# A change to a kernel

A Trainium2 kernel in raw Bass. Each change is traced through the code before it is run; then its result is given, and at the end why.

## The inputs

From the reference program:

~~~python
D_MODEL = 2048
BATCH = 1
SEQ = 256
DEPTH = 1
NUM_MIXERS = 2
EPS = 1e-6
ATT_HEAD_DIM = 64
ATT_Q_HEADS = D_MODEL // ATT_HEAD_DIM
ATT_KV_HEADS = ATT_Q_HEADS // 8
ATT_GROUP = ATT_Q_HEADS // ATT_KV_HEADS
WINDOW = 128
ATT_BLOCK = WINDOW
ROPE_THETA = 10000.0
QKV_WIDTH = (ATT_Q_HEADS + 2 * ATT_KV_HEADS) * ATT_HEAD_DIM
SSM_D_INNER = 2 * D_MODEL
SSM_HEAD_DIM = 64
SSM_HEADS = SSM_D_INNER // SSM_HEAD_DIM
SSM_GROUPS = 8
SSM_HEADS_PER_GROUP = SSM_HEADS // SSM_GROUPS
SSM_STATE = 128
SSM_CONV = 4
SSM_CHUNK = 256
SSM_CONV_DIM = SSM_D_INNER + 2 * SSM_GROUPS * SSM_STATE
SSM_IN_WIDTH = SSM_D_INNER + SSM_CONV_DIM + SSM_HEADS
SSM_NORM_GROUP = SSM_D_INNER // SSM_GROUPS
D_FF = -(-(8 * D_MODEL) // (3 * 256)) * 256
N_ATTN_LAYERS = (DEPTH + NUM_MIXERS - 1) // NUM_MIXERS
N_SSM_LAYERS = DEPTH // NUM_MIXERS
N_MEM = 256
GLA_HEADS = 4
GLA_DV = D_MODEL // 2
GLA_DK = GLA_DV // 2
GLA_HK = GLA_DK // GLA_HEADS
GLA_HV = GLA_DV // GLA_HEADS
GLA_GATE_RANK = 16
def setup_inputs(seed=0):
    out = dict(first_inputs(seed))
    for name, value in second_inputs(seed + 1).items():
        if name != "x":
            out[name + "_2"] = value
    return out
def setup_inputs(seed=0):
    import zlib
    import numpy as np
    out = dict(_drawn_inputs(seed))
    spreads = {}
    factors = {'mixer_norm': 8.0,
     'ffn_norm': 4.322,
     'attn_q_norm': 8.0,
     'attn_k_norm': 8.0,
     'attn_sinks': 6.657,
     'g_mix_2': 3.804,
     'b_a_2': 4.585,
     'g_gla_2': 8.0,
     'pool_scale_2': 6.435,
     'g_cross_2': 8.0,
     'g_mem_2': 8.0,
     'g_ffn_2': 17.067,
     'conv_b_2': 17.382,
     'g_final_2': 7.991}
    for name, (base, spread) in spreads.items():
        noise = np.random.default_rng([zlib.crc32(name.encode()), seed]).standard_normal(out[name].shape)
        drawn = base * np.exp(spread * noise) if base else spread * noise
        out[name] = jnp.asarray(drawn.astype(out[name].dtype))
    for name, factor in factors.items():
        out[name] = (out[name] * factor).astype(out[name].dtype)
    return out
~~~

## The kernel

This version passes the check below. Parts that the changes do not touch are left out, as marked.

~~~python
from collections import namedtuple
import numpy as np
import concourse.bass as bass
from concourse import mybir
from concourse.alu_op_type import AluOpType as ALU
F = mybir.dt.float32
FR = mybir.dt.float32r
I32 = mybir.dt.int32
BF = mybir.dt.bfloat16
ACT = mybir.ActivationFunctionType
AX = mybir.AxisListType
P = 128
# ... lines 13 to 16 left out
NRAW, NSPL, LA = 5, 4, 3
# ... lines 18 to 37 left out
Unit = namedtuple("Unit", "weight k col kind x xk banks begin end acc")
def weight_units():
    units = []
    def columns(w, col, kind, x, banks, ks=range(0, 16, 2)):
        for k in ks:
            units.append(Unit(w, k, col, kind, x, k, banks, k == ks[0], k == ks[-1], 0))
    def four(w, x, banks, k0=0, k1=16, tail=4):
        for a, k in two_first(k0, k1, tail):
            units.append(Unit(w, k, a * 512, "rows", x, k - k0, banks[a], k == k0, k == k1 - 2, a))
# ... lines 47 to 62 left out
    for n in range(4):
        columns("w_in_2", 4112 + n * 512, "rows", "A", (6, 7))
        columns("w_in_2", 6160 + n * 512, "rows", "A", (0, 1))
        columns("w_branch_2", n * 512, "rows", "C", (6, 7), range(0, 8, 2))
        columns("w_branch_2", n * 512, "rows", "C", (0, 1), range(8, 16, 2))
    for n in range(4):
        columns("w_out_2", n * 512, "rows", "B", ((6, 7), (0, 1))[n % 2])
    for n in range(4):
        columns("w_ckv_2", n * 512, "feature", "C", ((6, 7, 2, 3), (4, 5, 0, 1))[n % 2])
    for n in range(4):
        columns("w_cq_2", n * 512, "feature", "A", ((6, 7, 2, 3), (4, 5, 0, 1))[n % 2])
    for n in range(4):
        columns("w_ckv_2", 2048 + n * 512, "rows", "C", ((6, 7), (4, 5))[n % 2])
    four("w_co_2", "A", ((6, 7), (4, 5), (2, 3), (0, 1)))
    ffn("w_up_2", 0, "w_up_2", D_FF, "w_down_2", "C", (6, 7, 2, 3), (4, 5, 0, 1))
# ... lines 78 to 99 left out
SUBS = [(0, [0, 1, 2, 3]), (1, [0, 1]), (1, [2, 3]), (0, [4, 5, 6, 7]), (1, [4, 5]), (1, [6, 7])]
# ... lines 101 to 103 left out
ATTEND = {attend_slot(n): n for n in range(24)}
CHUNKS = [[(base + 96 * (ch // 4) + 16 * (ch % 4), ch) for ch in range(11)] for base in (U_F1, U_F2)]
def later(table, n):
    return {u + n: v for u, v in table.items()}
# ... lines 108 to 111 left out
class Chain:
    def __init__(self, engine, sem):
        self.engine, self.sem, self.n = engine, sem, 0
    def mark(self, inst):
        inst.then_inc(self.sem, 1)
        self.n += 1
        return self.n
    def wait(self):
        self.engine.wait_ge(self.sem, self.n)
class Region:
    def __init__(self, nc, offset, size):
        self.nc, self.offset, self.size, self.used = nc, offset, size, 0
    def new(self, used=0):
        self.used = used
    def take(self, name, shape, dt=F):
        n = 2 if dt == BF else 4
        for k in shape[1:]:
            n *= k
        t = self.nc.alloc_sbuf_tensor_at(name, shape, dt, offset=self.offset + self.used)
        self.used += (n + 31) // 32 * 32
        assert self.used <= self.size, (name, self.used, self.size)
        return t
# ... lines 134 to 140 stand in the diff
    gqc gs gqk ge gexp gx gp gsel gB gv sr go gsq gms grt og ogt ogh ogx sg m1 mg mT mxh mx2
    cc cs ckq csc cmx cexp cpn cpt cpT vm cpv oxh ox
    fsq fy fms frt frs yd ya"""
Sems = namedtuple("Sems", SEMAPHORES.split())
def build(nc, d):
    s = Sems(*[nc.alloc_semaphore("s_" + name) for name in SEMAPHORES.split()])
    raw_sem = [s.raw0, s.raw1, s.raw2, s.raw3, s.raw4]
    base = (nc.sbuf_base + 63) // 64 * 64
    whole = Region(nc, base, nc.sbuf_usable_end // 32 * 32 - base)
    raw = whole.take("raw", [P, NRAW, 2, 512])
    whi = whole.take("whi", [P, NSPL, 2, 512], FR)
    wlo = whole.take("wlo", [P, NSPL, 2, 512], FR)
    x = whole.take("x", [P, 2, D])
    space, X = {}, {}
    for n in "ABC":
        space[n] = Region(nc, whole.offset + whole.used, 32768)
        X[n] = whole.take(f"X{n}", [P, 16, 2, 256], FR)
    spk = whole.take("spk", [P, NPACK])
    rows = whole.take("rows", [P, NROWS])
    ones = whole.take("ones", [P, P])
    stats = whole.take("stats", [P, 96])
    wideX = whole.take("wideX", [P, 256])
    wideM = whole.take("wideM", [P, 256])
    diag = whole.take("diag", [P, 2, P])
    junk = whole.take("junk", [P, 512])
    M = Region(nc, whole.offset + whole.used, whole.size - whole.used)
    ps = nc.alloc_psum_tensor("ps", [P, 8, 512], F)
    def par(name):
        a, b = PACK[name]
        return spk[:, a:b]
# ... lines 171 to 180 stand in the diff
    pT = [M.take(f"pT{i}", [P, 512]) for i in range(NPT)]
    posi = M.take("posi", [P, 2], I32)
    posf = M.take("posf", [P, 2])
    angs = M.take("angs", [P, 2, 2, 32])
    kint = M.take("kint", [P, 2, 2, 32], I32)
    kflt = M.take("kflt", [P, 2, 2, 32])
    sc = M.take("sc", [P, 2, 2, 32])
    sm = M.take("sm", [P, 160])
    minus = M.take("minus", [P, 64])
    identb = M.take("identb", [P, P], BF)
    maskb = [M.take(f"maskb{i}", [P, 512], BF) for i in range(2)]
    M.new()
    ft, fu, fs = {}, {}, {}
    for e, width in ((0, 256), (1, 258)):
        M.new()
        ft[e] = [M.take(f"ft{e}{i}", [P, 4, 256]) for i in range(2)]
        fu[e] = [M.take(f"fu{e}{i}", [P, 4, width]) for i in range(2)]
        fs[e] = M.take(f"fs{e}", [P, 4, 256])
    B = space["B"]
# ... lines 200 to 222 left out
    mask = M.take("mask", [P, 8, P], I32)
# ... lines 224 to 233 left out
    space["A"].new(16384)
    mem = space["A"].take("mem", [P, 2, D])
# ... lines 236 to 244 left out
    space["A"].new()
    gf = space["A"].take("gf", [P, D])
    y = space["A"].take("y", [P, 2, D])
# ... lines 248 to 259 left out
    Q = {16 + 8 * c: c for c in range(4)}
    FEED = {}
    for (n, c), (u, bank) in FEEDS.items():
# ... lines 263 to 276 left out
    def final_columns(c):
        return slice(c * 512, (c + 1) * 512)
    def sync():
# ... lines 280 to 302 left out
        for u in range(3, U_END):
            if u == U_IN - 20:
                sp.dma_start(wa[:, :, :], d["w_in_2"][:, 3072:3088].rearrange("(k p) n -> p k n", p=P)).then_inc(s.wa, 16)
            if u == U_IN + 6:
# ... lines 307 to 311 left out
                sp.dma_start(mask[:, :, :], d["masks"]).then_inc(s.masks, 16)
# ... lines 313 to 324 left out
        sp.wait_ge(s.out, 64)
    def tensor():
        pe = nc.tensor
        def four(bank, c0, items, sem):
            for i, src in enumerate(items):
                t = pe.transpose(ps[:, bank, c0 + i * P:c0 + (i + 1) * P], src, ident)
            t.then_inc(sem, 1)
        def rows_unit(u, w):
            i = u % NSPL
            for j in range(2):
                for t in range(2):
                    o = ps[:, w.banks[t], :]
                    xh = X[w.x][:, w.xk + j, 0, t * P:(t + 1) * P]
                    xl = X[w.x][:, w.xk + j, 1, t * P:(t + 1) * P]
                    pe.matmul(o, xh, whi[:, i, j, :], start=w.begin and j == 0, stop=False)
                    pe.matmul(o, xh, wlo[:, i, j, :], start=False, stop=False)
                    end = pe.matmul(o, xl, whi[:, i, j, :], start=False, stop=w.end and j == 1)
            end.then_inc(s.unit, 1)
        def feature_unit(u, w):
# ... lines 344 to 353 stand in the diff
            src = mem if n == 3 else x
            if n == 0:
                pe.wait_ge((s.x0, s.x1, s.x2, s.x3)[c], 16)
                if c == 0:
                    pe.wait_ge(s.pack, 16)
            elif n == 3:
                pe.wait_ge(s.mem, 16)
            else:
                pe.wait_ge(s.res, FEED_RES[n] + c + 1)
            if (n, c) in FEED_PRIOR:
                pe.wait_ge(s.xlo, 2 * FEED_AT[FEED_PRIOR[n, c]] + 2)
            if (n, c) == (1, 1):
                pe.wait_ge(s.bx, 24)
            if (n, c) == (3, 0):
                pe.wait_ge(s.mx2, 8)
            if (n, c) == (3, 1):
                pe.wait_ge(s.ogx, 4)
            if (n, c) == (4, 2):
                pe.wait_ge(s.wide, 3)
            for h in range(2):
                four(bank + h, 0, [src[:, t, (4 * c + 2 * h + j) * P:(4 * c + 2 * h + j + 1) * P]
# ... lines 375 to 387 left out
            m.then_inc(s.wd, 1)
        def keys():
            pe.wait_ge(s.krope, 1)
            pe.wait_ge(s.xlo, 2 * FEED_AT[0, 2] + 2)
            four(4, 0, [kraw[:, t, i * P:(i + 1) * P] for t in range(2) for i in range(2)], s.ktr)
        def queries(c):
            pe.wait_ge(s.qrope, c + 1)
            for t in range(2):
                four((2, 0)[c % 2] + t, 0, [qraw[c % 2][:, t, i * P:(i + 1) * P] for i in range(4)], s.qtr)
        def scores(n):
            c, i = divmod(n, 6)
            qb, heads = SUBS[i]
            nk, b = 128 * (qb + 1), 4 + n % 2
            if i == 0:
                pe.wait_ge(s.qT, c + 1)
            if n == 0:
                pe.wait_ge(s.kT, 1)
                pe.wait_ge(s.mask, 1)
            if n >= 2:
# ... lines 407 to 414 stand in the diff
            if n:
                pe.wait_ge(s.pT, n)
            else:
                pe.wait_ge(s.xlo, 2 * FEED_AT[0, 3] + 2)
            four(6, 0, [sS[n % NS][:, m * P:(m + 1) * P] for m in range(4)], s.ptr)
        def values(n):
            c, i = divmod(n, 6)
            qb, heads = SUBS[i]
            pe.wait_ge(s.pT, n + 1)
            if n:
                pe.wait_ge(s.bx, n)
            for m, h in enumerate(heads):
                for kb in range(qb + 1):
                    e = pe.matmul(ps[64 * (h % 2):64 * (h % 2) + 64, 7, (m // 2) * P:(m // 2 + 1) * P],
                                  vt[:, kb, c * 64:c * 64 + 64],
                                  pT[n % NPT][:, (m * (qb + 1) + kb) * P:(m * (qb + 1) + kb + 1) * P],
                                  start=kb == 0, stop=kb == qb)
            e.then_inc(s.pv, 1)
        def gates_narrow():
            pe.wait_ge(s.wal, 1)
            pe.wait_ge(s.xlo, 2 * FEED_AT[2, 3] + 2)
            for k in range(16):
                pe.matmul(ps[0:16, 3, :], wah[:, k, :], X["A"][:, k, :, :], start=k == 0, stop=False)
                e = pe.matmul(ps[0:16, 3, 0:256], wal[:, k, :], X["A"][:, k, 0, :], start=False, stop=k == 15)
            e.then_inc(s.gn, 1)
        def gates_wide():
            pe.wait_ge(s.wa2, 16)
            pe.wait_ge(s.ba, 16)
            pe.wait_ge(s.aT, 1)
            pe.wait_ge(s.wide, 2)
            for t in range(2):
                e = pe.matmul(ps[:, 2 + t, :], aT[0:17, t * P:(t + 1) * P], wa2[:, :], start=True, stop=True)
            e.then_inc(s.gz, 1)
        def pool_means(c):
            if c == 0:
# ... lines 450 to 454 left out
            for i in range(4):
                f = 4 * c + i
                o = ps[:, 2 + i // 2, (i % 2) * 256:(i % 2) * 256 + 256]
                for half, lo, hi in ((0, 0, P), (1, P, 2 * P), (0, P, P + POOLS[-1])):
                    e = pe.matmul(o[:, lo:hi], pt[:, half, f * P:(f + 1) * P], poolM[:, half, f // 2, lo:hi],
                                  start=lo == half * P, stop=hi != 2 * P)
# ... lines 461 to 473 left out
        def decays():
# ... lines 475 to 477 left out
            for h in range(4):
                o = ps[:, 2 + h // 2, (h % 2) * 256:(h % 2) * 256 + 256]
                for half in range(2):
                    e = pe.matmul(o[:, half * P:], ls[:, half, h * P:(h + 1) * P], tri[:, half, half * P:],
                                  start=half == 0, stop=half == 1)
                if h % 2 == 1:
                    e.then_inc(s.cum, 1)
        def products(n):
            L = STEPS[n]
# ... lines 487 to 504 left out
        def gla_values(c):
# ... lines 506 to 509 left out
            for t in range(2):
                for i in range(2):
# ... lines 512 to 514 left out
                    for n, (l, half) in enumerate(terms):
                        e = pe.matmul(o, l, gv[:, half, h * 256:(h + 1) * 256], start=n == 0, stop=n == len(terms) - 1)
# ... lines 517 to 560 left out
        def operand(u, w):
# ... lines 562 to 564 left out
            elif U_WO <= u < U_F1 and w.acc == 0:
                pe.wait_ge(s.bx, 6 * (w.k // 4) + (6 if w.k % 4 else 3))
# ... lines 567 to 588 left out
        def banks_clear(u, w):
            if 16 <= u < U_WO:
                c = u // 8 - 1
                if c == 1:
                    pe.wait_ge(s.kv, 1)
                else:
                    pe.wait_ge(s.qT, c - 1)
            elif w.weight == "attn_w_o":
                if w.acc < 2:
                    pe.wait_ge(s.qT, 3 + w.acc)
# ... lines 599 to 671 left out
        q_turn, p_turn, p_values = later(Q, 4), later(ATTEND, 2), later(ATTEND, 3)
        wide_at, level_at = later(ROOT, 2), later(LEVEL, 1)
        gla_turn_at, merge_at, c_turn_at = later(GLA, 3), later(MERGE, 25), later(CSC, 2)
        for u, w in enumerate(UNITS):
# ... lines 676 to 683 left out
            if u in ATTEND:
                scores(ATTEND[u])
            if u in p_turn:
                chances(p_turn[u])
            if u in p_values:
                values(p_values[u])
# ... lines 690 to 714 left out
            if w.begin:
# ... lines 716 to 721 left out
    def scalar():
        act = nc.scalar
        def high(u):
# ... lines 725 to 727 left out
            act.copy(whi[:, u % NSPL, :, :], raw[:, u % NRAW, :, :]).then_inc(s.hi, 1)
# ... lines 729 to 737 left out
        def squares(n, c):
            src = mem if n == 3 else x
            ss = stat(n)[0]
            for t in range(2):
                if FEED_AT[n, c] or t:
                    act.wait_ge(s.sq, 2 * FEED_AT[n, c] + t)
                act.activation(junk[:, :], src[:, t, c * 512:(c + 1) * 512], ACT.Square,
                               accum_out=ss[:, t * 4 + c:t * 4 + c + 1]).then_inc(s.sq, 1)
        def root(n):
            ms = stat(n)[1]
            act.wait_ge(s.rms, n + 1)
            act.activation(ms, ms, ACT.Sqrt).then_inc(s.rrt, 1)
        def broadcast(n):
            act.wait_ge(s.wd, n)
            act.copy((wideM if n == 3 else wideX)[:, :], ps[:, ROOTS[n][1], 0:256]).then_inc(s.wide, 1)
        def kv_rows():
            act.wait_ge(s.unit, 8)
            act.wait_ge(s.rs, 1)
            for t in range(2):
                r = stat(0)[2][:, t:t + 1]
                act.activation(kraw[:, t, :], ps[:, t, 0:256], ACT.Identity, scale=r)
                e = act.activation(vt[:, t, :], ps[:, t, 256:512], ACT.Identity, scale=r)
            e.then_inc(s.kv, 1)
# ... lines 761 to 771 stand in the diff
            for t in range(2):
                e = act.activation(qraw[c % 2][:, t, :], ps[:, (2, 0)[c % 2] + t, :], ACT.Identity,
                                   scale=stat(0)[2][:, t:t + 1])
            e.then_inc(s.qe, 1)
            if c:
                act.wait_ge(s.qrope, c)
            else:
                act.wait_ge(s.krope, 1)
            act.wait_ge(s.qe, c + 1)
            act.activation(qtmp[:, :, :], qraw[c % 2][:, :, :], ACT.Square).then_inc(s.qsq, 1)
        def query_root(c):
            ms = sm[:, (c % 2) * 16:(c % 2) * 16 + 16]
            act.wait_ge(s.qms, c + 1)
            act.activation(ms, ms, ACT.Sqrt).then_inc(s.qrt, 1)
# ... lines 786 to 794 stand in the diff
            qb, heads = SUBS[i]
            nh, nk = len(heads), 128 * (qb + 1)
            o = sS[n % NS][:, :].rearrange("p (h k) -> p h k", k=nk)
            v = ps[:, 4 + n % 2, :].rearrange("p (h k) -> p h k", k=nk)
            at = 40 + 12 * (n % 8)
            mx, dn, es = (sm[:, at + 4 * j:at + 4 * j + nh] for j in range(3))
            q = (c % 2) * 16 + qb * 8 + heads[0]
            act.wait_ge(s.mx, n + 1)
            act.activation(es, es, ACT.Exp)
            for m in range(nh):
                e = act.activation(o[:, m, :], v[:, m, :], ACT.Exp, scale=sm[:, q + m:q + m + 1], bias=mx[:, m:m + 1],
                                   accum_out=dn[:, m:m + 1])
            e.then_inc(s.exp, 1)
        def chances(n):
            act.wait_ge(s.ptr, n + 1)
            act.copy(pT[n % NPT][:, :], ps[:, 6, :]).then_inc(s.pT, 1)
        def values(n):
            c, i = divmod(n, 6)
            qb, heads = SUBS[i]
            k0, nk = 4 * c + heads[0] // 2, len(heads) // 2
            act.wait_ge(s.pv, n + 1)
            act.copy(X["B"][:, k0:k0 + nk, 0, qb * P:(qb + 1) * P],
                     ps[:, 7, 0:nk * P].rearrange("p (k q) -> p k q", q=P)).then_inc(s.bxh, 1)
        def tile_copy(u, e, ch, which, f):
            w = UNITS[u - 1 - f]
            if f == 0:
                act.wait_ge(s.unit, u)
            act.activation(ft[e][which][:, f, :], ps[:, w.banks[f], 256:512], ACT.Copy).then_inc(s.fc, 1)
        def tile_conv(e, ch, which, f):
            n = which * NF + ch * 4 + f
            act.wait_ge(s.fu, tile(e, ch, which, f) + 1)
            act.activation(ft[e][which][:, f, :], fu[e][which][:, f, 2:258], ACT.Identity,
                           scale=gain("conv_w_2", 3 * n + 2), bias=gain("conv_b_2", n)).then_inc(s.fw, 1)
        def tile_silu(e, ch, f):
            if e == 0:
                act.wait_ge(s.fu, tile(e, ch, 0, f) + 1)
                v = fu[e][0][:, f, :]
            else:
                act.wait_ge(s.fv, tile(0, ch, 0, f) + 1)
                v = ft[e][0][:, f, :]
            act.activation(fs[e][:, f, :], v, ACT.Silu).then_inc(s.silu, 1)
        def tile_high(e, ch, f):
            act.wait_ge(s.fm, (e * 11 + ch) * 4 + f + 1)
            act.copy(X["B"][:, ch % 4 * 4 + f, 0, :], fs[e][:, f, :]).then_inc(s.hh, 1)
        def gates_high():
            act.wait_ge(s.wa, 16)
            act.wait_ge(s.unit, MI)
            act.copy(wah[:, :, :], wa[:, :, :]).then_inc(s.wah, 1)
        def gates_narrow():
            act.wait_ge(s.gn, 1)
            act.copy(am, ps[0:16, 3, 256:512]).then_inc(s.am, 1)
# ... lines 846 to 857 left out
        def pool_means(c):
            for b in range(2):
                act.wait_ge(s.pm, 2 * c + b + 1)
                act.copy(pooled[:, 4 * c + 2 * b:4 * c + 2 * b + 2, :],
                         ps[:, 2 + b, :].rearrange("p (f t) -> p f t", t=256)).then_inc(s.pc, 1)
        def pool_map(c):
            for gi in range(2):
                k = 4 * c + 2 * gi
                act.wait_ge(s.pw, 2 * c + gi + 1)
                for j in range(2):
                    e = act.activation(X["C"][:, 8 + k + j, 0, :], ps[:, 2 + gi, j * 256:(j + 1) * 256], ACT.Identity,
                                       scale=gain("pool_scale_2", k + j))
                e.then_inc(s.pxh, 1)
        def decays():
            for b in range(2):
                act.wait_ge(s.cum, b + 1)
                act.copy(bT[:, 2 * b:2 * b + 2, :], ps[:, 2 + b, :].rearrange("p (h t) -> p h t", t=256)).then_inc(s.bT, 1)
        def qk_copy(u, i):
# ... lines 876 to 878 left out
            act.activation(gt[:, f, :], ps[:, UNITS[u - 1 - f].banks[f], 256:512], ACT.Copy,
# ... lines 880 to 883 left out
        def level_last():
            act.wait_ge(s.gp, 17)
            act.copy(gB[:, :, :], ps[:, 2, :].rearrange("p (h t) -> p h t", t=P)).then_inc(s.gB, 1)
# ... lines 887 to 911 left out
        def gla_turn(c):
            for h in range(2):
                act.wait_ge(s.ogt, 2 * c + h + 1)
                for j in range(2):
                    k = 4 * c + 2 * h + j
                    e = act.activation(X["C"][:, k, 0, :], ps[:, (2, 4)[c] + h, j * 256:(j + 1) * 256], ACT.Identity,
# ... lines 918 to 926 left out
        def merge_turn(n):
            for h in range(2):
                act.wait_ge(s.mT, 2 * n + h + 1)
                for j in range(2):
                    e = act.copy(X["B"][:, 4 * n + 2 * h + j, 0, :], ps[:, 2 + h, j * 256:(j + 1) * 256])
                e.then_inc(s.mxh, 1)
        def cross_copy(u, i):
# ... lines 934 to 936 left out
            act.activation(ct[:, f, :], ps[:, UNITS[u - 1 - f].banks[f], 256:512], ACT.Copy).then_inc(s.cc, 1)
# ... lines 938 to 945 left out
        def cross_turn(h):
            act.wait_ge(s.cpt, h + 1)
            act.copy(cpT[h % 2][:, :, :].rearrange("p m t -> p (m t)"), ps[:, 3, :]).then_inc(s.cpT, 1)
# ... lines 949 to 954 left out
        def cross_values(h):
            for hh in range(2):
                act.wait_ge(s.cpv, 2 * h + hh + 1)
                for j in range(2):
                    e = act.copy(X["A"][:, 4 * h + 2 * hh + j, 0, :], ps[:, hh, j * 256:(j + 1) * 256])
# ... lines 960 to 972 left out
        q_root_at, q_turn = later(Q, 1), later(Q, 4)
        p_turn, p_values = later(ATTEND, 2), later(ATTEND, 3)
        wide_at, gla_root_at, gla_turn_at = later(ROOT, 2), later(GLA, 1), later(GLA, 3)
        merge_at, c_turn_at, level_exp_at = later(MERGE, 25), later(CSC, 2), later(LEVEL, 0)
        tiles1, tiles2 = later(TILES, 1), later(TILES, 2)
        high(0)
        done = 1
        for u in range(U_END + 1):
            if u in p_turn:
                chances(p_turn[u])
            if u in p_values:
                values(p_values[u])
# ... lines 985 to 991 left out
            if u in ATTEND:
                exponents(ATTEND[u])
# ... lines 994 to 1002 left out
            if u == 7:
                act.wait_ge(s.table, 1)
                act.activation(sc[:, :], angs[:, :], ACT.Sin).then_inc(s.sine, 1)
            if u == 8:
                kv_rows()
            if u == 9:
                act.wait_ge(s.kms, 1)
                act.activation(sm[:, 32:40], sm[:, 32:40], ACT.Sqrt).then_inc(s.krt, 1)
            if u == 12:
                keys()
            if u in Q:
                query_rows(Q[u])
# ... lines 1015 to 1085 left out
    def vector():
        dve = nc.vector
        own = Chain(dve, s.dve)
        def low(u):
            dve.wait_ge(s.hi, u + 1)
            dve.tensor_tensor(wlo[:, u % NSPL, :, :], raw[:, u % NRAW, :, :], whi[:, u % NSPL, :, :].bitcast(F),
# ... lines 1092 to 1102 left out
        def mean_square(n):
            ss, ms, _ = stat(n)
            own.mark(dve.reduce_sum(ms, ss.rearrange("p (t c) -> p t c", c=4), axis=AX.X))
# ... lines 1106 to 1125 left out
        def angles():
            dve.wait_ge(s.pos, 16)
            dve.wait_ge(s.rows_in, 16)
            own.mark(dve.tensor_copy(posf[:, :], posi[:, :]))
# ... lines 1130 to 1132 left out
            own.mark(e)
            own.wait()
            own.mark(dve.tensor_scalar(kflt[:, 1], angs[:, 1], float(np.float32(1 / (2 * np.pi))), None, ALU.mult))
            own.wait()
            own.mark(dve.tensor_copy(kint[:, 1], kflt[:, 1]))
            own.wait()
            own.mark(dve.tensor_copy(kflt[:, 1], kint[:, 1]))
        def angles_reduced():
# ... lines 1141 to 1144 left out
            for cc in (c1, c2, c3):
                own.wait()
                own.mark(dve.scalar_tensor_tensor(out=angs[:, 1], in0=kflt[:, 1], scalar=-cc, in1=angs[:, 1],
                                                  op0=ALU.mult, op1=ALU.add))
            own.wait()
            own.mark(dve.tensor_scalar(angs[:, 0], angs[:, 1], float(np.pi / 2), None, ALU.add))
        def angles_wrapped():
            for op, sign in ((ALU.is_gt, -1.0), (ALU.is_lt, 1.0)):
                own.wait()
                own.mark(dve.tensor_scalar(kflt[:, :], angs[:, :], -sign * float(np.pi), sign * float(2 * np.pi),
                                           op, ALU.mult))
                own.wait()
                own.mark(dve.tensor_tensor(angs[:, :], angs[:, :], kflt[:, :], ALU.add))
            lim = float(np.nextafter(np.float32(np.pi), np.float32(0)))
            own.wait()
            dve.tensor_scalar(angs[:, :], angs[:, :], lim, -lim, ALU.min, ALU.max).then_inc(s.table, 1)
        def rope_table(n, g):
            A, B2 = ropeA[n], ropeB[n]
            g1, g2 = rows[:, g:g + 32], rows[:, g + 32:g + 64]
            dve.wait_ge(s.sine, 1)
            for i in range(2):
                cos, sin = sc[:, 0, i, :], sc[:, 1, i, :]
                for o, a, b, sign in ((A[:, i, 0:32], cos, g1, 1.0), (A[:, i, 32:64], cos, g2, 1.0),
                                      (B2[:, i, 0:32], sin, g2, -1.0), (B2[:, i, 32:64], sin, g1, 1.0)):
                    e = dve.scalar_tensor_tensor(out=o, in0=a, scalar=sign, in1=b, op0=ALU.mult, op1=ALU.mult)
            e.then_inc(s.rope, 1)
        def mask_tables():
# ... lines 1172 to 1189 stand in the diff
            own.wait()
            return dve.tensor_tensor(v, v, w, ALU.add)
        def key_squares():
            ms = sm[:, 32:40]
            dve.wait_ge(s.ksq, 1)
            own.mark(dve.reduce_sum(ms.rearrange("p (t h) -> p t h", h=4),
                                    qtmp[:, :, 0:256].rearrange("p t (h e) -> p t h e", e=64), axis=AX.X))
            own.wait()
            dve.tensor_scalar(ms, ms, 1.0 / 64, EPS, ALU.mult, ALU.add).then_inc(s.kms, 1)
        def key_rotate():
            ms = sm[:, 32:40]
            dve.wait_ge(s.krt, 1)
            own.mark(dve.reciprocal(ms, ms))
            own.wait()
            for t in range(2):
                v = kraw[:, t, :].rearrange("p (h e) -> p h e", e=64)
                m = ms[:, t * 4:(t + 1) * 4].unsqueeze(2).to_broadcast([P, 4, 64])
                e = dve.tensor_tensor(v, v, m, ALU.mult)
            own.mark(e)
# ... lines 1209 to 1215 stand in the diff
            dve.wait_ge(s.qsq, c + 1)
            own.mark(dve.reduce_sum(ms.rearrange("p (t h) -> p t h", h=8),
                                    qtmp[:, :, :].rearrange("p t (h e) -> p t h e", e=64), axis=AX.X))
            own.wait()
            dve.tensor_scalar(ms, ms, 1.0 / 64, EPS, ALU.mult, ALU.add).then_inc(s.qms, 1)
        def query_first(c):
            ms = sm[:, (c % 2) * 16:(c % 2) * 16 + 16]
            dve.wait_ge(s.qrt, c + 1)
            own.mark(dve.reciprocal(ms, ms))
            own.wait()
# ... lines 1226 to 1234 stand in the diff
            nh, nk = len(heads), 128 * (qb + 1)
            at, q = 40 + 12 * (n % 8), 32 + (c % 2) * 16 + qb * 8 + heads[0]
            mx, dn, es = (sm[:, at + 4 * j:at + 4 * j + nh] for j in range(3))
            sink = minus[:, 8 * c + heads[0]:8 * c + heads[0] + nh]
            return c, nh, nk, mx, dn, es, minus[:, q:q + nh], sink
        def maxima(n):
            c, nh, nk, mx, dn, es, scale, sink = attend(n)
            dve.wait_ge(s.sco, n + 1)
            own.mark(dve.reduce_max(mx, ps[:, 4 + n % 2, :].rearrange("p (h k) -> p h k", k=nk), axis=AX.X))
            own.wait()
            own.mark(dve.tensor_tensor(mx, mx, scale, ALU.mult))
            own.wait()
            own.mark(dve.tensor_tensor(mx, mx, sink, ALU.min))
            own.wait()
            dve.tensor_tensor(es, mx, sink, ALU.subtract).then_inc(s.mx, 1)
        def chances(n):
            c, nh, nk, mx, dn, es, scale, sink = attend(n)
            o = sS[n % NS][:, :].rearrange("p (h k) -> p h k", k=nk)
            dve.wait_ge(s.exp, n + 1)
            own.mark(dve.tensor_tensor(dn, dn, es, ALU.add))
            own.wait()
            own.mark(dve.reciprocal(dn, dn))
            own.wait()
            for m in range(nh):
                e = dve.tensor_scalar(o[:, m, :], o[:, m, :], dn[:, m:m + 1], None, ALU.mult)
            e.then_inc(s.pn, 1)
        def values(n):
            c, i = divmod(n, 6)
            qb, heads = SUBS[i]
            k0, nk = 4 * c + heads[0] // 2, len(heads) // 2
            dve.wait_ge(s.bxh, n + 1)
            dve.tensor_tensor(X["B"][:, k0:k0 + nk, 1, qb * P:(qb + 1) * P],
                              ps[:, 7, 0:nk * P].rearrange("p (k q) -> p k q", q=P),
                              X["B"][:, k0:k0 + nk, 0, qb * P:(qb + 1) * P].bitcast(F), ALU.subtract).then_inc(s.bx, 1)
        def tile_sum(u, e, ch, which, f):
            n = tile(e, ch, which, f)
            t, off = ft[e][which][:, f, :], 2 * e
            dve.wait_ge(s.fc, n + 1)
            dve.scalar_tensor_tensor(out=t, in0=ps[:, UNITS[u - 1 - f].banks[f], 0:256], scalar=1.0, in1=t,
                                     op0=ALU.mult, op1=ALU.add).then_inc(s.fsum, 1)
            dve.wait_ge(s.fsum, n + 1)
            if f == 0 and ch == 0:
                dve.wait_ge(s.wide, (1, 5)[e])
            dve.tensor_tensor(fu[e][which][:, f, off:off + 256], t, wideX[:, :], ALU.mult).then_inc(s.fu, 1)
        def tile_conv(e, ch, which, f):
            n, t = tile(0, ch, which, f), ft[e][which][:, f, :]
            w = which * NF + ch * 4 + f
            dve.wait_ge(s.fw, n + 1)
            own.mark(dve.scalar_tensor_tensor(out=t, in0=fu[e][which][:, f, 1:257], scalar=gain("conv_w_2", 3 * w + 1),
                                              in1=t, op0=ALU.mult, op1=ALU.add))
            own.wait()
            dve.scalar_tensor_tensor(out=t, in0=fu[e][which][:, f, 0:256], scalar=gain("conv_w_2", 3 * w), in1=t,
                                     op0=ALU.mult, op1=ALU.add).then_inc(s.fv, 1)
        def tile_product(e, ch, f):
# ... lines 1289 to 1301 left out
        def gates_low():
            dve.wait_ge(s.wah, 1)
            dve.tensor_tensor(wal[:, :, :], wa[:, :, :], wah[:, :, :].bitcast(F), ALU.subtract).then_inc(s.wal, 1)
            own.mark(dve.memset(aT[:, :], 1.0))
        def gates_narrow():
            dve.wait_ge(s.am, 1)
            own.mark(dve.tensor_tensor(am, ps[0:16, 3, 0:256], am, ALU.add))
# ... lines 1309 to 1311 left out
        def gates_abs():
            dve.wait_ge(s.gz, 1)
            for t in range(2):
                own.mark(dve.tensor_scalar(lt[:, t, :], ps[:, 2 + t, :], -1.0, None, ALU.mult))
# ... lines 1316 to 1324 left out
        def pool_map(c):
            for gi in range(2):
                k = 4 * c + 2 * gi
                dve.wait_ge(s.pxh, 2 * c + gi + 1)
                for j in range(2):
                    e = dve.scalar_tensor_tensor(
                        out=X["C"][:, 8 + k + j, 1, :], in0=ps[:, 2 + gi, j * 256:(j + 1) * 256],
                        scalar=gain("pool_scale_2", k + j), in1=X["C"][:, 8 + k + j, 0, :].bitcast(F),
                        op0=ALU.mult, op1=ALU.subtract)
                e.then_inc(s.px, 1)
        def qk_sum(u, i):
            f = i % 4
            dve.wait_ge(s.gqc, i + 1)
            dve.scalar_tensor_tensor(out=gt[:, f, :], in0=ps[:, UNITS[u - 1 - f].banks[f], 0:256],
# ... lines 1339 to 1342 left out
        def level_select(n):
            L = STEPS[n]
            for t in range(2):
                src = ps[:, (2, 4)[n % 2] + t, :].rearrange("p (h t) -> p h t", t=P)
                o, m = gA[:, t, :, :], mask[:, n, :]
                if L:
                    src = ps[:, (2, 4)[n % 2] + t, 0:256].rearrange("p (h b l) -> p h b l", h=4, l=L)
# ... lines 1350 to 1355 left out
                dve.copy_predicated(o, m, src).then_inc(s.gsel, 1)
        def level_scaled(n):
            L = STEPS[n]
            ev, xv, qv, kv = (level_view(t, L) for t in (gE, gX, gq, gk))
            dve.wait_ge(s.gexp, n)
            dve.tensor_tensor(xv[:, :, 0:L], kv[:, :, 0:L], ev[:, :, 0:L], ALU.mult)
            dve.tensor_tensor(xv[:, :, L:2 * L], qv[:, :, L:2 * L], ev[:, :, L:2 * L], ALU.mult).then_inc(s.gx, 1)
        def level_exponents(n):
            L = STEPS[n]
# ... lines 1365 to 1368 left out
        def level(n):
            if n == 0:
                dve.wait_ge(s.bT, 2)
                dve.wait_ge(s.masks, 16)
                own.mark(dve.memset(gA[:, :, :, :], 0.0))
# ... lines 1374 to 1386 left out
        def gla_norm(c):
            col = gs[:, c * 8:c * 8 + 4]
            dve.wait_ge(s.grt, c + 1)
            own.mark(dve.reciprocal(col, col))
# ... lines 1391 to 1400 left out
        def gla_turn(c):
            for h in range(2):
                dve.wait_ge(s.ogh, 2 * c + h + 1)
                for j in range(2):
                    k = 4 * c + 2 * h + j
                    e = dve.scalar_tensor_tensor(
                        out=X["C"][:, k, 1, :], in0=ps[:, (2, 4)[c] + h, j * 256:(j + 1) * 256],
                        scalar=gain("g_gla_2", k), in1=X["C"][:, k, 0, :].bitcast(F), op0=ALU.mult, op1=ALU.subtract)
# ... lines 1409 to 1415 left out
        def merge_second(u, n):
# ... lines 1417 to 1420 left out
            own.mark(e)
# ... lines 1422 to 1433 left out
        def cross_sum(u, i):
            f, n = i % 4, i // 4 % 4
            dve.wait_ge(s.cc, i + 1)
            dve.scalar_tensor_tensor(out=ct[:, f, :], in0=ps[:, UNITS[u - 1 - f].banks[f], 0:256], scalar=1.0,
# ... lines 1438 to 1443 left out
        def cross_max(h):
            mx = csm[:, h * 4:h * 4 + 2]
            dve.wait_ge(s.csc, h + 1)
            own.mark(dve.reduce_max(mx, ps[:, 2, :].rearrange("p (t m) -> p t m", t=2), axis=AX.X))
            own.wait()
            dve.tensor_scalar(mx, mx, -(512 ** -0.5), None, ALU.mult).then_inc(s.cmx, 1)
        def cross_norm(h):
            dn = csm[:, h * 4 + 2:h * 4 + 4]
            dve.wait_ge(s.cexp, h + 1)
            own.mark(dve.reciprocal(dn, dn))
            own.wait()
            for t in range(2):
                e = dve.tensor_scalar(cp[h % 2][:, t, :], cp[h % 2][:, t, :], dn[:, t:t + 1], None, ALU.mult)
            e.then_inc(s.cpn, 1)
        def cross_values(h):
            for hh in range(2):
                dve.wait_ge(s.oxh, 2 * h + hh + 1)
                for j in range(2):
                    k = 4 * h + 2 * hh + j
                    e = dve.tensor_tensor(X["A"][:, k, 1, :], ps[:, hh, j * 256:(j + 1) * 256],
                                          X["A"][:, k, 0, :].bitcast(F), ALU.subtract)
                e.then_inc(s.ox, 1)
        def last_gain(c):
            if c == 0:
                dve.wait_ge(s.gf, 16)
            dve.wait_ge(s.res, len(RES) - 3 + c)
            for t in range(2):
# ... lines 1471 to 1477 stand in the diff
        dve.memset(ones[:, :], 1.0).then_inc(s.ones, 1)
        done = 0
        for u in range(U_END + 1):
            if u in ATTEND:
                maxima(ATTEND[u])
            if u in CSC:
                cross_max(CSC[u])
            if u == 0:
                low(0)
                done = 1
                feed(0, 0, 4)
            while done <= min(split_until(u) - 1, LAST) or (u >= LAST - 1 and done <= LAST):
                low(done)
                done += 1
            if u in RESID:
                residual(u, RESID[u])
            for n, c, bank in FEED.get(u, []):
                if (n, c) != (0, 0):
# ... lines 1496 to 1504 left out
            if u == 6:
                angles_wrapped()
            if u == 7:
                rope_table("q", 0)
            if u == 8:
                rope_table("k", 64)
                key_squares()
            if u == 9:
                key_rotate()
            if u == 12:
                mask_tables()
            if u in p_values:
                values(p_values[u])
            if u in ATTEND:
                chances(ATTEND[u])
            if u in Q:
                query_squares(Q[u])
            if u in q_first:
# ... lines 1523 to 1528 stand in the diff
                if e == 0 and which == 1:
                    tile_product(e, ch, f)
            if u in tiles1:
                e, ch, which, f = tiles1[u]
                if e == 1:
                    tile_conv(e, ch, which, f)
                    if which == 1:
                        tile_product(e, ch, f)
                elif which == 1:
                    tile_low(e, ch, f)
            if u in tiles2:
                e, ch, which, f = tiles2[u]
                if e == 1 and which == 1:
                    tile_low(e, ch, f)
            if u == U_F2 + 5:
                dve.wait_ge(s.cpv, 8)
                for i in range(2):
                    e = dve.memset(fu[1][i][:, :, 0:2], 0.0)
                e.then_inc(s.fzero, 1)
# ... lines 1548 to 1612 left out
    own = np.where(i[None, :] <= i[:, None], 0, NEG).astype(np.float32)
# ... lines 1614 to 1622 left out
    tri, pool, masks, own, prev, freq = constants()
# ... lines 1624 to 1642 left out
~~~

## The check

Each version is built for the chip and then run in the instruction-level simulator with its race detector on. The run must end, and the outputs must be finite and agree with the reference within bounds. A version can fail by a data race, a semaphore race, a deadlock, NaN or inf, wrong values, a read of memory that it has not written, or a refusal by the build. The simulator fills memory that was never written with NaN and refuses most reads of bytes that still belong to an earlier tile.

## Change 1, to the kernel above

~~~diff
--- before.py
+++ after.py
@@ -134,7 +134,7 @@
 SEMAPHORES = """raw0 raw1 raw2 raw3 raw4 hi lo unit
     x0 x1 x2 x3 pack pack2 rows_in pos poolM wpool wa wa2 ba masks mem gf out
     act dve ones xtr xhi xlo sq rms rrt rs dg wd wide res
-    table sine rope mask kv ksq kms krt krope ktr kT
+    table sine rope mask kzero kv ksq kms krt krope ktr kT
     qe qsq qms qrt qrs qrope qtr qT sco mx exp pn ptr pT pv bxh bx
     fc fsum fu fw fv silu fm hh hx fzero
     wah wal gn am aT gz lt ln ls pe pm pc pw pxh px cum bT
@@ -171,10 +171,10 @@
     ident = par("ident")
     qraw = [space["C"].take(f"qraw{i}", [P, 2, 512]) for i in range(2)]
     qtmp = space["C"].take("qtmp", [P, 2, 512])
-    qT = [space["C"].take(f"qT{i}", [64, 8, 256]) for i in range(2)]
+    qT = [space["C"].take(f"qT{i}", [P, 4, 256]) for i in range(2)]
     vt = space["C"].take("vt", [P, 2, 256])
     kraw = space["C"].take("kraw", [P, 2, 256])
-    kT = M.take("kT", [64, 4, 256])
+    kT = [M.take(f"kT{i}", [P, 4, 256]) for i in range(2)]
     ropeA = {n: M.take(f"ropeA{n}", [P, 2, 64]) for n in "qk"}
     ropeB = {n: M.take(f"ropeB{n}", [P, 2, 64]) for n in "qk"}
     sS = [M.take(f"sS{i}", [P, 512]) for i in range(NS)]
@@ -344,10 +344,13 @@
             i = u % NSPL
             for j in range(2):
                 both = X[w.x][:, w.xk + j, :, :]
+                for f in range(4):
+                    b, c = w.banks[f], slice(f * P, (f + 1) * P)
+                    pe.matmul(ps[:, b, :], whi[:, i, j, c], both, start=w.begin and j == 0, stop=False)
+            for j in range(2):
                 high = X[w.x][:, w.xk + j, 0, :]
                 for f in range(4):
                     b, c = w.banks[f], slice(f * P, (f + 1) * P)
-                    pe.matmul(ps[:, b, :], whi[:, i, j, c], both, start=w.begin and j == 0, stop=False)
                     end = pe.matmul(ps[:, b, 0:256], wlo[:, i, j, c], high, start=False, stop=w.end and j == 1)
             end.then_inc(s.unit, 1)
         def feed(n, c, bank):
@@ -407,8 +410,8 @@
                 pe.wait_ge(s.exp, n - 1)
             pe.matmul(ps[:, b, :], identb[:, :], maskb[qb][:, :], start=True, stop=False)
             for m, h in enumerate(heads):
-                e = pe.matmul(ps[:, b, m * nk:(m + 1) * nk], qT[c % 2][:, h, qb * P:(qb + 1) * P], kT[:, c, 0:nk],
-                              start=False, stop=m == len(heads) - 1)
+                e = pe.matmul(ps[:, b, m * nk:(m + 1) * nk], qT[c % 2][:, h // 2, qb * P:(qb + 1) * P],
+                              kT[h % 2][:, c, 0:nk], start=False, stop=m == len(heads) - 1)
             e.then_inc(s.sco, 1)
         def chances(n):
             pe.wait_ge(s.pn, n + 1)
@@ -761,11 +764,13 @@
             act.wait_ge(s.kv, 1)
             act.activation(qtmp[:, :, 0:256], kraw[:, :, :], ACT.Square).then_inc(s.ksq, 1)
         def keys():
+            keyT = ps[:, 4, :].rearrange("p (t j k) -> p t j k", t=2, k=P)
+            act.wait_ge(s.kzero, 1)
             act.wait_ge(s.ktr, 1)
-            for t in range(2):
-                for i in range(4):
-                    e = act.copy(kT[:, i, t * P:(t + 1) * P],
-                                 ps[64 * (i % 2):64 * (i % 2) + 64, 4, t * 256 + (i // 2) * P:t * 256 + (i // 2) * P + P])
+            for i in range(4):
+                for half in range(2):
+                    e = act.copy(kT[half][64 * half:64 * half + 64, i, :].rearrange("p (t k) -> p t k", k=P),
+                                 keyT[64 * (i % 2):64 * (i % 2) + 64, :, i // 2, :])
             e.then_inc(s.kT, 1)
         def query_rows(c):
             act.wait_ge(s.unit, 16 + 8 * c)
@@ -786,9 +791,8 @@
         def queries(c):
             for t in range(2):
                 act.wait_ge(s.qtr, 2 * c + t + 1)
-                for h in range(2):
-                    e = act.copy(qT[c % 2][:, h:8:2, t * P:(t + 1) * P],
-                                 ps[64 * h:64 * h + 64, (2, 0)[c % 2] + t, :].rearrange("p (i n) -> p i n", n=P))
+                e = act.copy(qT[c % 2][:, :, t * P:(t + 1) * P],
+                             ps[:, (2, 0)[c % 2] + t, :].rearrange("p (i n) -> p i n", n=P))
             e.then_inc(s.qT, 1)
         def exponents(n):
             c, i = divmod(n, 6)
@@ -1172,18 +1176,24 @@
             dve.wait_ge(s.pack2, 16)
             own_mask, prev_mask = par("own"), par("prev")
             dve.tensor_copy(identb[:, :], ident)
+            for half in range(2):
+                e = dve.memset(kT[half][64 - 64 * half:128 - 64 * half, :, :], 0.0)
+            e.then_inc(s.kzero, 1)
             own.mark(dve.tensor_scalar(minus[:, 0:32], rows[:, 128:160], -1.0, None, ALU.mult))
             for i in range(4):
                 dve.tensor_copy(maskb[0][:, i * P:(i + 1) * P], own_mask)
                 e = dve.tensor_copy(maskb[1][:, i * P:(i + 1) * P], own_mask if i % 2 else prev_mask)
             e.then_inc(s.mask, 1)
-        def rotate(src, tmp, n, nh, t):
+        def rotate_swap(src, tmp, n, nh, t):
             v = src[:, t, :].rearrange("p (h e) -> p h e", e=64)
             w = tmp[:, t, 0:nh * 64].rearrange("p (h e) -> p h e", e=64)
             for h in range(2):
                 b = ropeB[n][:, t, h * 32:h * 32 + 32].unsqueeze(1).to_broadcast([P, nh, 32])
                 e = dve.tensor_tensor(w[:, :, h * 32:h * 32 + 32], v[:, :, 32 - h * 32:64 - h * 32], b, ALU.mult)
             own.mark(e)
+        def rotate_sum(src, tmp, n, nh, t):
+            v = src[:, t, :].rearrange("p (h e) -> p h e", e=64)
+            w = tmp[:, t, 0:nh * 64].rearrange("p (h e) -> p h e", e=64)
             own.wait()
             a = ropeA[n][:, t, :].unsqueeze(1).to_broadcast([P, nh, 64])
             own.mark(dve.tensor_tensor(v, v, a, ALU.mult))
@@ -1209,7 +1219,8 @@
             dve.wait_ge(s.rope, 2)
             own.wait()
             for t in range(2):
-                e = rotate(kraw, qtmp, "k", 4, t)
+                rotate_swap(kraw, qtmp, "k", 4, t)
+                e = rotate_sum(kraw, qtmp, "k", 4, t)
             e.then_inc(s.krope, 1)
         def query_squares(c):
             ms = sm[:, (c % 2) * 16:(c % 2) * 16 + 16]
@@ -1226,9 +1237,12 @@
             dve.tensor_scalar(ms, ms, 0.125, None, ALU.mult).then_inc(s.qrs, 1)
             dve.wait_ge(s.qrs, c + 1)
             own.mark(dve.tensor_scalar(minus[:, 32 + (c % 2) * 16:48 + (c % 2) * 16], ms, -1.0, None, ALU.mult))
-            own.mark(rotate(qraw[c % 2], qtmp, "q", 8, 0))
+            rotate_swap(qraw[c % 2], qtmp, "q", 8, 0)
         def query_second(c):
-            rotate(qraw[c % 2], qtmp, "q", 8, 1).then_inc(s.qrope, 1)
+            own.mark(rotate_sum(qraw[c % 2], qtmp, "q", 8, 0))
+        def query_third(c):
+            rotate_swap(qraw[c % 2], qtmp, "q", 8, 1)
+            rotate_sum(qraw[c % 2], qtmp, "q", 8, 1).then_inc(s.qrope, 1)
         def attend(n):
             c, i = divmod(n, 6)
             qb, heads = SUBS[i]
@@ -1471,7 +1485,7 @@
                 dve.tensor_tensor(y[:, t, c * 512:(c + 1) * 512], x[:, t, c * 512:(c + 1) * 512],
                                   gf[:, c * 512:(c + 1) * 512], ALU.mult).then_inc(s.fy, 1)
         inverse_at = later(ROOT, 1)
-        q_first, q_second, p_values = later(Q, 1), later(Q, 2), later(ATTEND, 3)
+        q_first, q_second, q_third, p_values = later(Q, 1), later(Q, 2), later(Q, 3), later(ATTEND, 3)
         tiles1, tiles2 = later(TILES, 1), later(TILES, 2)
         gla_norm_at, gla_turn_at = later(GLA, 1), later(GLA, 3)
         m1_at, m2_at, merge_at, c_norm_at = later(MERGE, 20), later(MERGE, 24), later(MERGE, 25), later(CSC, 1)
@@ -1523,6 +1537,8 @@
                 query_first(q_first[u])
             if u in q_second:
                 query_second(q_second[u])
+            if u in q_third:
+                query_third(q_third[u])
             if u in TILES:
                 e, ch, which, f = TILES[u]
                 tile_sum(u, e, ch, which, f)
~~~

### Trace

1. Hunks in order.
 - `SEMAPHORES` gains `kzero`.
 - `qT` goes from `[64, 8, 256]` to `[P, 4, 256]` in region C. `kT` goes from one `[64, 4, 256]` tensor to two `[P, 4, 256]` tensors in M.
 - `feature_unit` issues all high-weight matmuls for j = 0, 1 first, then all low-weight ones.
 - `scores` contracts over 128 partitions with `qT[..][:, h // 2, ..]` and `kT[h % 2]`.
 - ScalarE `keys` waits `kzero` and writes each key head into both `kT` tensors from bank 4.
 - ScalarE `queries` makes one 128-partition copy per t.
 - `mask_tables` adds two memsets and the `kzero` increment.
 - `rotate` becomes `rotate_swap` and `rotate_sum`; the key loop calls both.
 - The query rotation spreads over `query_first`, `query_second` and `query_third`, at Q+1, Q+2 and Q+3.

2. Semaphores. `kzero` sits in the string from which both `Sems` and the allocations are built. The list has 140 names, against the 256 on the core, of which some are reserved. It is incremented once, by `e.then_inc(s.kzero, 1)`, and waited on once at 1. No clear is printed, so no other increment can meet that wait.

3. Region C. Old bytes: qraw 2*4096, qtmp 4096, qT 2*8192, vt 2048, kraw 2048, in all 32768. New total is 24576, so it fits. qT0 stays at 12288 and the others move: qT1 to 16384, vt to 20480, kraw to 22528. One X["C"] chunk is 2*256*4 = 2048 bytes, so these are chunks 6-7, 8-9, 10 and 11. Can a later writer of X["C"] now hit a live tile? Feed (1,0) writes chunks 0 to 3 of X["A"], not the qraw bytes. Feed (1,1) writes X["A"] too, and its TensorE side has `pe.wait_ge(s.bx, 24)`: all 24 value products are finished, hence every score before them. The writers of X["C"] all come after (1,1). Closed on the printed lines.

4. Region M. `kT` was 4*256*4 = 4096 bytes per partition and is now 8192, a growth of 4096. NS, NPT, NPACK and NROWS are left out, so the total cannot be formed. The lines that would decide it are not printed. The printed part of this layout is kT 8192, rope 2048, angle tables 2048, sm 640, minus 256, identb 256, masks 2048 and 64, about 15.5 KB, plus 2048 for each sS and pT. Fixed tiles outside M come to about 174 KB plus spk and rows, out of about 208 KiB. Nothing printed shows an overflow.

5. `feature_unit`. For bank `w.banks[0]` at the first k: the j=0 high matmul has start=True and clears that bank; the j=1 high has start=False and adds. The j=0 low and j=1 low then add into columns 0:256. The four f use four different banks, so no start clears another group's bits. The Trainium skill's PSUM page says a clear covers the bank and the quadrants written; here each bank is cleared once, before anything accumulates in it. `stop` is on the j=1 low matmul of the last k, the last write to that bank. The `s.unit` increment stays on the last matmul issued, j=1 and f=3, and the TensorE page states that matmuls complete in program order. Operands are the same slots and chunks. The sum is the same up to rounding order.

6. Key layout. TensorE `keys` transposes t, i into bank 4 at (2t+i)*128. `keyT` splits 512 as t=2, j=2, k=128, so `keyT[.., t, j, k]` is column t*256+j*128+k, matching the removed expression. For head i=3: source partitions 64:128, j=1. half=0 writes `kT[0][0:64, 3, :]`, half=1 writes `kT[1][64:128, 3, :]`. Both sides have shape [64, 2, 128]. All start partitions are 0 or 64. The removed copy also moved partitions 64:128 to 0:64; now 0:64 to 64:128 is used as well. ScalarE may read PSUM and write SBUF; the skill states no ban on differing start partitions for it.

7. Who writes the other halves? `kT[half][64 - 64 * half:128 - 64 * half]` gives 64:128 for half 0 and 0:64 for half 1. With step 6 all 128 partitions of both tensors are written, all four heads and 256 columns. Order to TensorE: memsets, `kzero`, ScalarE waits it, `kT`, TensorE `pe.wait_ge(s.kT, 1)`. Does the increment on the second memset cover the first? The skill calls VectorE strict FIFO. In addition `s.mask`, taken after several later VectorE instructions, is waited on by TensorE before scores. Closed.

8. Does `kzero` create a cycle? ScalarE `keys` at u=12 waits for VectorE `mask_tables` at u=12. VectorE has to pass its `low` calls, feeds and the key rotation at u=9 first. `key_rotate` waits `krt`, which ScalarE gives at u=9, and `ktr` already needs `krope`. The `low` calls at u=12 need `hi` from ScalarE; ScalarE's scheduling lines for `high` are left out, and the shown order suggests they precede the `u == 12` branch, as VectorE's do. `mask_tables` itself waits only on the `pack2` DMA. No printed line closes a loop.

9. Scores. `qT` after one copy holds, for pair i, head 2i in partitions 0:64 and head 2i+1 in 64:128, because each transpose takes qraw columns i*128:(i+1)*128. For h=5: pair 2, `kT[1]`, whose upper half holds the keys and lower half zeros. The product is the head-5 dot product alone, provided head 4's data are finite. Both t are copied before `qT` is incremented, so no unwritten column multiplies the zeros. The column span m*nk and the stop on the last head are unchanged. Both operands are float32 over 128 partitions.

10. Rotation. `query_first` writes qtmp row t=0 and marks it. `query_second` begins with `own.wait()`, covering that mark and every later one, then multiplies, waits, adds and is marked. `query_third` swaps t=1; its `rotate_sum` waits own, which includes the t=0 sum, before the final add carries `qrope`. Can anything overwrite qtmp between Q+1 and Q+3? ScalarE's next Square into it waits `s.qrope` at c. qraw[c%2] is refilled only two groups later, behind that same chain. Closed.

11. Does the third stage come too late? TensorE and ScalarE turn queries at Q+4. VectorE reaches `query_third` in its Q+3 pass, after any `values` of that pass, which needs TensorE and ScalarE work from passes up to Q+3. Scores with i=0 wait `qT`, so no score slot of this group may stand at or before Q+3. For Q=40 (c=3) the order is 41, 42, 43, then 44. At c=0 the passes are 17, 18, 19, then 20. No cycle appears.

12. Weighing. The riskiest new access is TensorE reading the zero halves of `kT`; it is closed by `act.wait_ge(s.kzero, 1)` followed by `pe.wait_ge(s.kT, 1)`. The M growth and the unseen ScalarE order remain the only open points, neither with a printed fault. The forecast is a pass.

Verdict before the run: it passes the check (chance of passing: 86 in 100).

### Result

The version passed the check.

## Why change 1 passed

A near version failed with a data race:

~~~text
PsumBankConflict: PSUM bank conflict (core 0): PE WRITE(ps) and the earlier PE WRITE(ps) both use PSUM bank 4, partitions 0-31, and nothing orders them: the earlier instruction is PE instruction #298 and engine PE is only synchronized with PE instructions through #284. PSUM collision: two Tensor Engine matmuls from different row tiles (stationary operands at SBUF partitions 0 and 64, tiling mode 64x128) write the same PSUM bank quadrant (partitions 0-127 and 0-127) without ordering. The PE array runs different row tiles of one tiling mode concurrently; on trn2 this is NRT error 1004 (PSUM_COLLISION) at 4 or more fp32 columns per matmul and silently wrong sums at 1-2 columns.
[cut]
~~~

From that version to this one (the hunks that bear on the fault; 9 others are left out):

~~~diff
--- before.py
+++ after.py
@@ -135,5 +135,5 @@
     x0 x1 x2 x3 pack pack2 rows_in pos poolM wpool wa wa2 ba masks mem gf out
     act dve ones xtr xhi xlo sq rms rrt rs dg wd wide res
-    table sine rope mask kv ksq kms krt krope ktr kT
+    table sine rope mask kzero kv ksq kms krt krope ktr kT
     qe qsq qms qrt qrs qrope qtr qT sco mx exp pn ptr pT pv bxh bx
     fc fsum fu fw fv silu fm hh hx fzero
@@ -175,5 +175,5 @@
     vt = space["C"].take("vt", [P, 2, 256])
     kraw = space["C"].take("kraw", [P, 2, 256])
-    kT = M.take("kT", [P, 4, 256])
+    kT = [M.take(f"kT{i}", [P, 4, 256]) for i in range(2)]
     ropeA = {n: M.take(f"ropeA{n}", [P, 2, 64]) for n in "qk"}
     ropeB = {n: M.take(f"ropeB{n}", [P, 2, 64]) for n in "qk"}
@@ -411,7 +411,6 @@
             pe.matmul(ps[:, b, :], identb[:, :], maskb[qb][:, :], start=True, stop=False)
             for m, h in enumerate(heads):
-                rows64 = slice(64 * (h % 2), 64 * (h % 2) + 64)
-                e = pe.matmul(ps[:, b, m * nk:(m + 1) * nk], qT[c % 2][rows64, h // 2, qb * P:(qb + 1) * P],
-                              kT[rows64, c, 0:nk], start=False, stop=m == len(heads) - 1)
+                e = pe.matmul(ps[:, b, m * nk:(m + 1) * nk], qT[c % 2][:, h // 2, qb * P:(qb + 1) * P],
+                              kT[h % 2][:, c, 0:nk], start=False, stop=m == len(heads) - 1)
             e.then_inc(s.sco, 1)
         def chances(n):
@@ -767,9 +765,10 @@
             act.activation(qtmp[:, :, 0:256], kraw[:, :, :], ACT.Square).then_inc(s.ksq, 1)
         def keys():
+            keyT = ps[:, 4, :].rearrange("p (t j k) -> p t j k", t=2, k=P)
+            act.wait_ge(s.kzero, 1)
             act.wait_ge(s.ktr, 1)
-            keyT = ps[:, 4, :].rearrange("p (t j k) -> p t j k", t=2, k=P)
             for i in range(4):
                 for half in range(2):
-                    e = act.copy(kT[64 * half:64 * half + 64, i, :].rearrange("p (t k) -> p t k", k=P),
+                    e = act.copy(kT[half][64 * half:64 * half + 64, i, :].rearrange("p (t k) -> p t k", k=P),
                                  keyT[64 * (i % 2):64 * (i % 2) + 64, :, i // 2, :])
             e.then_inc(s.kT, 1)
@@ -1178,4 +1177,7 @@
             own_mask, prev_mask = par("own"), par("prev")
             dve.tensor_copy(identb[:, :], ident)
+            for half in range(2):
+                e = dve.memset(kT[half][64 - 64 * half:128 - 64 * half, :, :], 0.0)
+            e.then_inc(s.kzero, 1)
             own.mark(dve.tensor_scalar(minus[:, 0:32], rows[:, 128:160], -1.0, None, ALU.mult))
             for i in range(4):
~~~

The easiest place to break is `scores`. The new layout puts even heads in partitions 0:64 of `qT` and odd heads in 64:128, while all heads of one call write the same bank `b = 4 + n % 2`.

The near version multiplied only the half it needed, `qT[c % 2][rows64, h // 2, ...]` with `kT[rows64, c, 0:nk]`. Its message says "stationary operands at SBUF partitions 0 and 64, tiling mode 64x128" wrote bank 4 without ordering. The colliding pair is likely an even and an odd head of one score group; the message gives #298 without its source line. The deciding rule is in the message and on the skill's PSUM page: different row tiles may not write one bank at the same time, and software must order them.

Here the stationary operand is `qT[c % 2][:, h // 2, qb * P:(qb + 1) * P]`, all 128 partitions, so the heads do not use different row tiles. The other head's rows are cancelled because `kT[h % 2]` holds zeros there, written by `dve.memset(kT[half][64 - 64 * half:128 - 64 * half, :, :], 0.0)`. `act.wait_ge(s.kzero, 1)` and TensorE's waits on `s.kT` and `s.mask` put those zeros before the first score. The simulator pass does not show chip behaviour; a chip run is not run.

The trace in hindsight. The forecast was right. Step 9 decided it: it establishes the 128-partition contraction, and step 7 shows that every byte of both `kT` tensors is written first. The trace is incomplete, though: it never asked whether score matmuls start at partitions 0 and 64 and share a bank, which is the risk the near run exposes, and step 12 ranked the zero halves as riskiest instead.

Step 3 rests on the left-out feed destinations, so its "Closed on the printed lines" claims too much; step 4 rests on left-out sizes, step 8 on ScalarE's unprinted `high` schedule, and step 11 on the unprinted `attend_slot`. The pass settles the space doubt of step 4 and shows that the schedules of steps 8 and 11 end in the simulator.

To carry over. When heads are packed into partition halves 0:64 and 64:128, check whether matmuls on the two halves write the same PSUM bank without ordering; contracting over all 128 partitions with zeros in the unused half avoids the row-tile collision, provided the zeros are written first.
